# A change to a kernel

A Trainium2 kernel in raw Bass. Each change is traced through the code before it is run; then its result is given, and at the end why.

## The inputs

From the reference program:

~~~python
D_MODEL = 1024
BATCH = 1
SEQ = 512
DEPTH = 2
DEC_BATCH = 8
DEC_SEQ = 16
PAST_LEN = 128
CHUNK = 64
EPS = 1e-6
BRANCHES = 4
A_HEADS = 8
A_KV_HEADS = 2
A_GROUP = A_HEADS // A_KV_HEADS
A_HEAD_DIM = 64
WINDOW = 128
A_WIN_CHUNKS = WINDOW // CHUNK
A_SCALE = A_HEAD_DIM ** -0.5
N_BUCKETS = 32
MAX_DISTANCE = 128
POOL_WINDOWS = (2, 4, 8, 16)
POOL_GROUPS = 4
POOL_GROUP_DIM = 128
POOL_WIDTH = POOL_GROUPS * POOL_GROUP_DIM
POOL_HIST = max(POOL_WINDOWS) - 1
C_HEADS = 8
C_Q_RANK = 256
C_KV_RANK = 128
C_NOPE_DIM = 64
C_ROPE_DIM = 32
C_V_DIM = 64
C_SCALE = (C_NOPE_DIM + C_ROPE_DIM) ** -0.5
ROPE_BASE = 10000.0
Q_BLOCK = 128
CONV_WIDTH = 512
CONV_K = 31
D_FF = -(-8 * D_MODEL // (3 * 256)) * 256
IN_SIZES = (A_HEADS * A_HEAD_DIM, A_KV_HEADS * A_HEAD_DIM, A_KV_HEADS * A_HEAD_DIM, POOL_WIDTH,
            C_Q_RANK, C_KV_RANK, C_ROPE_DIM, 2 * CONV_WIDTH, BRANCHES * D_MODEL)
IN_COLS = sum(IN_SIZES)
kernel_name = 'hybrid_streaming_encoder_step'
~~~

The reference program's inputs, by name, type and shape:

~~~text
x_prompt: float32 [1, 512, 1024]
x_sample: float32 [8, 16, 1024]
cache_mla_ckv: float32 [2, 8, 128, 128]
cache_mla_kpe: float32 [2, 8, 128, 32]
cache_swa_k: float32 [2, 8, 128, 2, 64]
cache_swa_v: float32 [2, 8, 128, 2, 64]
state_pool: float32 [2, 8, 15, 512]
state_conv: float32 [2, 8, 30, 512]
norm_mix: float32 [2, 1024]
norm_ffn: float32 [2, 1024]
norm_final: float32 [1024]
w_in: float32 [2, 1024, 6816]
swa_sinks: float32 [2, 8]
rel_bias: float32 [32, 8]
w_o_a: float32 [2, 512, 1024]
w_pool: float32 [2, 4, 128, 128]
pool_scale: float32 [2, 512]
w_o_b: float32 [2, 512, 1024]
c_q_norm: float32 [2, 256]
w_uq: float32 [2, 256, 768]
c_kv_norm: float32 [2, 128]
w_uk: float32 [2, 128, 512]
w_uv: float32 [2, 128, 512]
w_o_c: float32 [2, 512, 1024]
conv_w: float32 [2, 31, 512]
conv_b: float32 [2, 512]
conv_ln_g: float32 [2, 512]
conv_ln_b: float32 [2, 512]
w_o_d: float32 [2, 512, 1024]
w_out: float32 [2, 1024, 1024]
w_ff_gate: float32 [2, 1024, 2816]
w_ff_up: float32 [2, 1024, 2816]
w_ff_down: float32 [2, 2816, 1024]
~~~

## The kernel

This version passes the check below. Parts that the changes do not touch are left out, as marked.

~~~python
import math
from contextlib import ExitStack
import concourse.bass as bass
import numpy as np
from concourse import mybir
F32 = mybir.dt.float32
F32R = mybir.dt.float32r
ACT = mybir.ActivationFunctionType
ALU = mybir.AluOpType
AX = mybir.AxisListType
P = 128
L = 2
DM = 1024
KT = DM // P
NP = 512
NB, NQ = 8, 16
NS = NB * NQ
T = NP + NS
HALF = T // 2
PT1 = NP - HALF
PAST = 128
SK = PAST + NQ
EPS = 1e-6
CHUNK = 64
NH, NKV, GRP, HD = 8, 2, 4, 64
A_SCALE = HD ** -0.5
C_SCALE = (64 + 32) ** -0.5
SKEYS = 64 + NQ
TAPS = 31
CH, PH = TAPS - 1, 15
NBUCKET = 32
RELW = 192
FF = 2816
FC = FF // P // 2
K6, K5 = 6, 5
UW = DM
BIG = float(2.0 ** 100)
V_GMIX, V_GFFN, V_CQN, V_CKVN, V_PSC, V_CB, V_LNG, V_LNB, V_CW, V_SNKP, V_SNKS, NVEC = (
    0, 8, 16, 18, 19, 23, 27, 31, 35, 159, 163, 164)
A_UNITS = 22
M_PAIRS = 4 * KT
CB = 4 * NH + NB
USES = A_UNITS // 2 + M_PAIRS + KT // 2 + 2 * (FC + KT // 2)
UNITS = A_UNITS + 2 * M_PAIRS + KT + 2 * (2 * FC + 2 * KT)
BRANCH_D, BRANCH_B, BRANCH_A, BRANCH_C = range(4)
def _bank_uses():
    u = [(("norm", 0, h), 4 + h) for h in range(2)]
    u += [(("ckvn", h), 4 + h) for h in range(2)]
    u += [(("cqn", h), 4 + h) for h in range(2)]
    u += [(("lnm", h), 4 + h) for h in range(2)]
    u += [(("lnv", h), 4 + h) for h in range(2)]
    u += [(("pool", g, h), 6 + h) for g in range(4) for h in range(2)]
    u += [(("kpe", h), 6 + h) for h in range(2)]
    u += [("ckvtok", 4), ("smptok", 5), (("vwin", 0), 6), (("vwin", 1), 7)]
# ... lines 55 to 76 left out
BANK, N_BANK_USES, BANK_TOTAL = _bank_uses()
class Signal:
    def __init__(self, sem, per_layer, credit=0):
        self.sem, self.per, self.credit = sem, per_layer, credit
    def at(self, layer, k):
        return layer * self.per + (k + self.credit)
def encoder(nc, io):
    ctx = ExitStack()
    with ctx:
        base = -(-nc.sbuf_base // 64) * 64
        def sb(name, shape, dt, offset):
            size = -(-int(np.prod(shape[1:])) * 4 // 32) * 32
            assert base + offset + size <= nc.sbuf_usable_end, (name, offset + size)
            return nc.alloc_sbuf_tensor_at(name, shape, dt, offset=base + offset), offset + size
        at = 0
        h_hi, at = sb("h_hi", [P, KT, T], F32R, at)
        h_lo, at = sb("h_lo", [P, KT, T], F32R, at)
        w_raw, w_hi, w_lo = [None] * 2, [None] * 2, [None] * 2
# ... lines 95 to 98 left out
        x, at = sb("x", [P, KT, T], F32, at)
        ident, at = sb("ident", [P, P], F32, at)
        ones, at = sb("ones", [P, P], F32, at)
        dup, at = sb("dup", [64, P], F32, at)
        cs, at = sb("cos_sin", [65, T], F32, at)
        bias_p, at = sb("bias_prompt", [P, 4, P], F32, at)
        bias_s, at = sb("bias_sample", [P, SKEYS], F32, at)
        vec, at = sb("vec", [P, NVEC], F32, at)
        gfin, at = sb("gain_final", [P, KT], F32, at)
        pinv, at = sb("pool_first", [P, 4, 16], F32, at)
        eps, at = sb("eps", [P, 1], F32, at)
        small, at = sb("small", [P, 64], F32, at)
        sg, at = sb("gate", [P, T], F32, at)
        t2a, at = sb("prod0", [P, T], F32, at)
        t2b, at = sb("prod1", [P, T], F32, at)
        t2 = [t2a, t2b]
        sq0, at = sb("square0", [P, T], F32, at)
        sq1, at = sb("square1", [P, T], F32, at)
        sq = [sq0, sq1]
        rstd, at = sb("rstd", [P, T], F32, at)
        wuq, at = sb("w_uq", [P, 2, NH * P], F32, at)
        wuk, at = sb("w_uk", [P, NH, P], F32, at)
        wuv, at = sb("w_uv", [P, NH * 64], F32, at)
        wpl, at = sb("w_pool", [P, 4, P], F32, at)
        kTs, at = sb("k_sample", [P, NB, SKEYS], F32, at)
        Vs, at = sb("v_sample", [SKEYS, NB, P], F32, at)
        ccT, at = sb("ckv_cache_t", [P, NB, PAST], F32, at)
        cct, at = sb("ckv_cache_tok", [P, NB, P], F32, at)
        kpc, at = sb("kpe_cache", [64, NB, PAST], F32, at)
        ntk, at = sb("ckv_new_tok", [NQ, NB, P], F32, at)
        R = at
# ... lines 130 to 160 left out
        S, PT = [S0, S1], [PT0, PTb]
# ... lines 162 to 170 left out
        o = R
        o_hi, o = sb("o_hi", [P, 4, T], F32R, o)
        o_lo, o = sb("o_lo", [P, 4, T], F32R, o)
        macc, o = sb("merged", [P, KT, T], F32, o)
        ost, o = sb("o_branch", [P, 4, T], F32, o)
        o = R
        f_hi, o = sb("f_hi", [P, FC, T], F32R, o)
        f_lo, o = sb("f_lo", [P, FC, T], F32R, o)
        relb, _ = sb("rel_bias_sb", [NBUCKET, NH], F32, R)
        hot, _ = sb("bucket_hot", [NBUCKET, RELW], F32, R + 64)
        relv, _ = sb("rel_values", [NH, RELW], F32, R + 64 + RELW * 4)
        G = [ctx.enter_context(nc.psum_tensor(f"gemm{s}", [P, 2, 512], F32)) for s in range(2)]
        B = {b: ctx.enter_context(nc.psum_tensor(f"side{b}", [P, 512], F32)) for b in range(4, 8)}
        def sem(name):
            return ctx.enter_context(nc.semaphore(name))
        def signal(name, per, credit=0):
            return Signal(sem(name), per, credit)
        loaded = sem("consts_loaded")
        rel_product = sem("rel_product")
        rel_copied = sem("rel_copied")
        rel_parked = sem("rel_parked")
        bias_loaded = sem("bias_loaded")
        eps_set = sem("eps_set")
        passed = {e: sem(f"waits_passed_{e}") for e in ("pool", "pe")}
        w_loaded = [signal(f"w_loaded{s}", UNITS // 2 * 16) for s in range(2)]
        w_high = signal("w_high", UNITS)
        w_split = signal("w_split", UNITS, 2)
        unit_done = signal("unit_done", UNITS, 2)
        g_free = [signal(f"gemm_read{s}", 2 * USES, 1) for s in range(2)]
        pe_step = signal("pe_row_tile", 8)
        side = signal("side_filled", N_BANK_USES)
        b_free = {b: signal(f"side_read{b}", BANK_TOTAL[b], 1) for b in range(4, 8)}
        sq_ready = signal("sq_ready", 23)
        sq_used = signal("sq_used", 18)
        rstd_ready = signal("rstd_ready", 5)
        t_ready = signal("normed_ready", 2 * KT, 1)
        hi_ready = signal("h_high", 3 * KT)
        h_ready = signal("h_split", 3 * KT, 1)
        vec_loaded = signal("vec_loaded", 16)
        wts_loaded = signal("small_weights_loaded", 64)
        cache_loaded = signal("caches_loaded", 80)
        hist_loaded = signal("hist_loaded", 32)
        hist_zeroed = signal("hist_zeroed", 2)
        conv_step = signal("conv_step", 8 * TAPS)
        ln_centred = signal("ln_centred", 3)
# ... lines 216 to 236 left out
        o_high = signal("o_high", 16)
        o_split = signal("o_split", 16)
        prod = signal("gated_product", 3 * 8)
        merged = signal("merged", M_PAIRS + 1)
        ff_high = signal("ff_high", 2 * FC)
        ff_ready = signal("ff_split", 2 * FC)
        final_t = sem("final_tile")
        final_out = [sem(f"final_out{s}") for s in range(2)]
        halves = [(0, slice(0, HALF)), (1, slice(HALF, T))]
        def stat(j, n, w=4):
            return small[:, 32 * (j % 2) + n:32 * (j % 2) + n + w]
        def awidth(j):
            return 64 if j == 0 else (P if j < 8 else SKEYS)
        def layer_of(ap, i):
            dims = " ".join("abcdef"[:len(ap.shape) - 2])
            return ap[bass.ds(i, 1)].rearrange(f"z y {dims} -> (z y) {dims}")
        def whole(t):
            return t[(slice(None),) * len(t.shape)]
        block = ctx.enter_context(nc.Block())
        def evacuated(eng, l, name):
            _, bank, k = BANK[name]
            eng.wait_ge(b_free[bank].sem, b_free[bank].at(l, k + 1))
        def read_unit(eng, l, u):
            eng.wait_ge(g_free[u % 2].sem, g_free[u % 2].at(l, 2 * (u // 2) + 2))
        @block.sync
        def _(eng):
            for dst, src in ((ident, "ident"), (ones, "ones"), (dup, "dup"), (cs, "cs"), (gfin, "g_final"),
                             (pinv, "pinv"), (relb, "rel_bias"), (hot, "hot"), (x, "x")):
                eng.dma_start(whole(dst), io[src]).then_inc(loaded, 16)
            eng.wait_ge(rel_copied, 1)
            for q in range(CHUNK // 16):
                eng.dma_start(io["rel_scr"][:, 16 * q:16 * q + 16, :],
                              relv[:, :].unsqueeze(1).to_broadcast([NH, 16, RELW])).then_inc(rel_parked, 16)
            eng.wait_ge(rel_parked, 16 * 4)
            scr = io["rel_scr"].tensor
            row, plane = RELW - 1, CHUNK * RELW
            for hh in range(2):
                eng.dma_start(bias_p[64 * hh:64 * hh + 64, :, :],
                              bass.AP(scr, hh * plane + 63, [[row, 64], [2 * plane, 4], [1, P]])).then_inc(bias_loaded, 16)
            for h in range(NH):
                eng.dma_start(bias_s[NQ * h:NQ * h + NQ, :],
                              bass.AP(scr, h * plane + 63, [[row, NQ], [1, SKEYS]])).then_inc(bias_loaded, 16)
            with eng.Fori(0, L) as l:
                def one(name):
                    return layer_of(io[name], l)
                eng.wait_ge(h_ready.sem, h_ready.at(l, 0))
                eng.wait_ge(parked.sem, parked.at(l, 0))
                eng.wait_ge(outs.sem, outs.at(l, 0))
                eng.dma_start(vec[:, :], one("vec")).then_inc(vec_loaded.sem, 16)
                eng.dma_start(wpl[:, :, :], one("w_pool")).then_inc(wts_loaded.sem, 16)
                eng.dma_start(wuq[:, :, :], one("w_uq")).then_inc(wts_loaded.sem, 16)
                eng.dma_start(wuk[64:128, :, :], one("w_uk")).then_inc(wts_loaded.sem, 16)
                eng.dma_start(wuv[:, :], one("w_uv")).then_inc(wts_loaded.sem, 16)
                def unit(index, s, src, width):
                    eng.wait_ge(w_split.sem, w_split.at(l, index - 1))
                    eng.dma_start(w_raw[s][:, 0:width], src).then_inc(w_loaded[s].sem, 16)
                with eng.Fori(0, A_UNITS // 2) as i:
                    for s in range(2):
                        unit(i * 2 + s, s, layer_of(io["ws_in"], l * A_UNITS + i * 2 + s), UW)
                eng.dma_start(kTs[:, :, 0:64], one("k_full")[:, :, 64:128]).then_inc(cache_loaded.sem, 16)
                eng.dma_start(Vs[0:64, :, :], one("v_tok")).then_inc(cache_loaded.sem, 16)
                eng.dma_start(ccT[:, :, :], one("ckv_t")).then_inc(cache_loaded.sem, 16)
                eng.dma_start(cct[:, :, :], one("ckv_tok")).then_inc(cache_loaded.sem, 16)
                eng.dma_start(kpc[:, :, :], one("kpe_t")).then_inc(cache_loaded.sem, 16)
                with eng.Fori(0, M_PAIRS) as i:
                    unit(i * 2 + A_UNITS, 0, layer_of(io["ws_gate"], l * M_PAIRS + i), UW)
                    unit(i * 2 + (A_UNITS + 1), 1, layer_of(io["ws_proj"], l * M_PAIRS + i), 4 * P)
                with eng.Fori(0, KT // 2) as i:
                    for s in range(2):
                        unit(i * 2 + (A_UNITS + 2 * M_PAIRS + s), s,
                             layer_of(io["ws_out"], l * KT + i * 2 + s), UW)
                for c in range(2):
                    u0 = A_UNITS + 2 * M_PAIRS + KT + c * (2 * FC + 2 * KT)
                    with eng.Fori(0, FC) as i:
                        unit(i * 2 + u0, 0, layer_of(io["ws_fg"], l * 2 * FC + c * FC + i), UW)
                        unit(i * 2 + (u0 + 1), 1, layer_of(io["ws_fu"], l * 2 * FC + c * FC + i), UW)
                    with eng.Fori(0, KT) as i:
                        unit(i * 2 + (u0 + 2 * FC), 0, layer_of(io["ws_d6"], l * 2 * KT + c * KT + i), K6 * P)
                        unit(i * 2 + (u0 + 2 * FC + 1), 1, layer_of(io["ws_d5"], l * 2 * KT + c * KT + i), K5 * P)
            eng.wait_ge(outs.sem, outs.at(L, 0))
            eng.wait_ge(parked.sem, parked.at(L, 0))
            for s in range(2):
                eng.wait_ge(final_out[s], 16 * KT // 2)
        @block.gpsimd
        def _(eng):
            eng.sem_inc(w_split.sem, w_split.credit)
            with eng.Fori(0, L) as l:
                def split(pair, s, width):
                    eng.wait_ge(w_loaded[s].sem, w_loaded[s].at(l, pair * 16 + 16))
                    eng.wait_ge(unit_done.sem, unit_done.at(l, pair * 2 + (s - 1)))
                    eng.sem_inc(passed["pool"], 1)
                    eng.tensor_copy(w_hi[s][:, 0:width], w_raw[s][:, 0:width]).then_inc(w_high.sem, 1)
                    eng.wait_ge(w_high.sem, w_high.at(l, pair * 2 + (s + 1)))
                    eng.tensor_tensor(w_lo[s][:, 0:width], w_raw[s][:, 0:width],
                                      w_hi[s][:, 0:width].bitcast(F32), ALU.subtract).then_inc(w_split.sem, 1)
                def pairs(first, count, w0, w1):
                    with eng.Fori(0, count) as i:
                        split(i + first, 0, w0)
                        split(i + first, 1, w1)
                pairs(0, A_UNITS // 2, UW, UW)
                pairs(A_UNITS // 2, M_PAIRS, UW, 4 * P)
                pairs(A_UNITS // 2 + M_PAIRS, KT // 2, UW, UW)
                for c in range(2):
                    p0 = A_UNITS // 2 + M_PAIRS + KT // 2 + c * (FC + KT)
                    pairs(p0, FC, UW, UW)
                    pairs(p0 + FC, KT, K6 * P, K5 * P)
        @block.tensor
        def _(eng):
            eng.sem_inc(unit_done.sem, unit_done.credit)
            eng.wait_ge(loaded, 16 * 9)
            eng.matmul(B[7][0:NH, 0:RELW], relb[:, :], hot[:, :], start=True, stop=True).then_inc(rel_product, 1)
            eng.wait_ge(rel_copied, 1)
            def products(dst, s, kk, hi, lo, first=True, last=True, ready=None):
                for k in range(kk):
                    if ready:
                        ready(k)
                    wh, wl = w_hi[s][:, k * P:(k + 1) * P], w_lo[s][:, k * P:(k + 1) * P]
                    for part, (w, r) in enumerate(((wh, hi), (wh, lo), (wl, hi))):
                        for hf, cols in halves:
                            mm = eng.matmul(dst[:, hf, 0:HALF], w, r[:, k, cols],
                                            start=first and k == 0 and part == 0,
                                            stop=last and k == kk - 1 and part == 2)
                return mm
            def layer_norm_sum(l, a, sq0_index):
                for k in range(KT):
                    eng.wait_ge(sq_ready.sem, sq_ready.at(l, sq0_index + k + 1))
                    for hf, cols in halves:
                        if k == 0:
                            fill(l, ("norm", a, hf))
                        mm = eng.matmul(B[4 + hf][:, 0:HALF], ones[:, :], sq[(sq0_index + k) % 2][:, cols],
                                        start=(k == 0), stop=(k == KT - 1))
                        if k == KT - 1 and hf == 0:
                            mm.then_inc(side.sem, 1)
                    if k < KT - 1:
                        mm.then_inc(sq_used.sem, 1)
                mm.then_inc(side.sem, 1)
            def fill(l, name):
                _, bank, k = BANK[name]
                eng.wait_ge(b_free[bank].sem, b_free[bank].at(l, k))
                return B[bank]
            with eng.Fori(0, L) as l:
                def weights(index):
                    eng.wait_ge(w_split.sem, w_split.at(l, index + 1))
                def psum(s, use):
                    eng.wait_ge(g_free[s].sem, g_free[s].at(l, 2 * use))
                layer_norm_sum(l, 0, 0)
                def h_tile(first):
                    return lambda k: eng.wait_ge(h_ready.sem, h_ready.at(l, first + k + 1))
                for i in range(1):
                    for s in range(2):
                        weights(s)
                        psum(s, 0)
                        products(G[s], s, KT, h_hi, h_lo, ready=h_tile(0)).then_inc(unit_done.sem, 1)
                with eng.Fori(1, A_UNITS // 2) as i:
                    for s in range(2):
                        weights(i * 2 + s)
                        psum(s, i)
                        products(G[s], s, KT, h_hi, h_lo).then_inc(unit_done.sem, 1)
                def colsum(name, tiles, waits, square=None):
                    for n, tile in enumerate(tiles):
                        waits(n)
                        for hf, cols in halves:
                            if n == 0:
                                fill(l, (name, hf))
                            mm = eng.matmul(B[4 + hf][:, 0:HALF], ones[:, :], tile[:, cols],
                                            start=(n == 0), stop=(n == len(tiles) - 1))
                            if n == len(tiles) - 1:
                                mm.then_inc(side.sem, 1)
                        if square is not None and n < len(tiles) - 1:
                            mm.then_inc(sq_used.sem, 1)
                def sq_tiles(first, n):
                    return [sq[(first + k) % 2] for k in range(n)], \
                        lambda k: eng.wait_ge(sq_ready.sem, sq_ready.at(l, first + k + 1))
                colsum("ckvn", *sq_tiles(8, 1), square=True)
                colsum("cqn", *sq_tiles(9, 2), square=True)
                eng.wait_ge(conv_step.sem, conv_step.at(l, 8 * TAPS))
                colsum("lnm", [y[:, t, :] for t in range(4)], lambda n: None)
                colsum("lnv", *sq_tiles(11, 4), square=True)
                for g in range(4):
                    eng.wait_ge(pooled.sem, pooled.at(l, g + 1))
                    if g == 0:
                        eng.wait_ge(wts_loaded.sem, wts_loaded.at(l, 64))
                    for hf, cols in halves:
                        bank = fill(l, ("pool", g, hf))
                        eng.matmul(bank[:, 0:HALF], wpl[:, g, :], pld[:, cols], start=True, stop=True)\
                           .then_inc(side.sem, 1)
                eng.wait_ge(kpe_rot.sem, kpe_rot.at(l, 1))
# ... lines 424 to 429 left out
                for t in range(4):
                    mm = eng.transpose(bank[:, t * P:(t + 1) * P], ckvT[:, t * P:(t + 1) * P], ident[:, :])
                mm.then_inc(side.sem, 1)
                bank = fill(l, "smptok")
                eng.transpose(bank[:, 0:P], ckvT[:, NP:T], ident[:, :])
                read_unit(eng, l, 17)
                eng.transpose(bank[:, P:2 * P], vT[:, NP:T], ident[:, :]).then_inc(side.sem, 1)
                for n in (1, 2, 3, 0, 4, 5, 6, 7):
# ... lines 438 to 442 left out
                    if n in (0, 7):
                        mm.then_inc(side.sem, 1)
                def a_scores(j):
                    bank, w = fill(l, ("As", j)), awidth(j)
                    if j >= 8:
                        eng.sem_inc(passed["pe"], 1)
                    for c in range(4):
                        for kv in range(2):
                            part = slice(64 * kv, 64 * kv + 64)
                            if j < 8:
                                if c // 2 != kv:
                                    continue
                                if c == 2:
                                    mm.then_inc(pe_step.sem, 1)
                                    eng.wait_ge(pe_step.sem, pe_step.at(l, j + 1))
                                    eng.sem_inc(passed["pe"], 1)
# ... lines 459 to 461 left out
                            else:
                                b = 4 * (j - 8) + c
                                mm = eng.matmul(bank[part, c * w:(c + 1) * w],
                                                qT[part, 4 * NP + 64 * b:4 * NP + 64 * b + 64],
                                                kTs[part, b, :], start=True, stop=True)
                    mm.then_inc(side.sem, 1)
                def a_values(j):
                    w = awidth(j)
# ... lines 470 to 473 left out
                    for c in range(4):
                        mm = eng.transpose(bank[0:w, c * P:(c + 1) * P], S[j % 2][:, c * w:(c + 1) * w], ident[:, :])
                    mm.then_inc(side.sem, 1)
                    evacuated(eng, l, ("At", j))
                    bank = fill(l, ("Av", j))
                    if j == 0:
                        eng.sem_inc(passed["pe"], 1)
                    for kv in range(2):
# ... lines 482 to 485 left out
                        else:
                            for c in range(4):
                                mm = eng.matmul(bank[part, 64 * c:64 * c + 64], Vs[:, 4 * (j - 8) + c, part],
                                                PT[j % 2][0:w, P * c + 64 * kv:P * c + 64 * kv + 64],
                                                start=True, stop=True)
                    mm.then_inc(side.sem, 1)
                read_unit(eng, l, 16)
                for u in range(18, 22):
# ... lines 494 to 508 left out
                for h in range(NH):
                    for hf, cols in halves:
                        bank = fill(l, ("Cq", h, hf))
                        for k in range(2):
                            mm = eng.matmul(bank[:, 0:HALF], wuq[:, k, h * P:(h + 1) * P], cq[:, k, cols],
                                            start=(k == 0), stop=(k == 1))
                        mm.then_inc(side.sem, 1)
                    for hf, cols in halves:
                        bank = fill(l, ("Cl", h, hf))
                        eng.matmul(bank[:, 0:HALF], wuk[64:128, h, :], qn[64:128, cols], start=True, stop=True)\
                           .then_inc(side.sem, 1)
                    def scores(i):
                        bank, w = fill(l, ("Cs", h, i)), P * (i + 1)
                        q = slice(P * i, P * i + P)
                        eng.matmul(bank[:, 0:w], qlat[:, q], ckvT[:, 0:w], start=True, stop=False)
                        if i:
                            eng.matmul(bank[:, 0:P * i], qpe[0:64, q], kpeT[0:64, 0:P * i], start=False, stop=False)
                        eng.matmul(bank[:, P * i:w], qpe[:, q], kpeT[:, P * i:w], start=False, stop=True)\
                           .then_inc(side.sem, 1)
                    def turn(i):
                        eng.wait_ge(c_norm.sem, c_norm.at(l, 4 * h + i + 1))
                        bank = fill(l, ("Ct", h, i))
                        for k in range(i + 1):
                            mm = eng.transpose(bank[:, k * P:(k + 1) * P], S[i % 2][:, k * P:(k + 1) * P], ident[:, :])
                        mm.then_inc(side.sem, 1)
                    def values(i):
                        evacuated(eng, l, ("Ct", h, i))
                        if i == 0:
                            fill(l, ("Cv", h))
                        for k in range(i + 1):
                            mm = eng.matmul(B[6][:, i * P:(i + 1) * P], ctok[:, k, :], PT[i % 2][:, k * P:(k + 1) * P],
                                            start=(k == 0), stop=(k == i))
                        return mm
# ... lines 542 to 560 left out
                def s_scores(b):
                    bank = fill(l, ("Ss", b))
                    new = slice(NP + NQ * b, NP + NQ * (b + 1))
                    ql = qls[:, b, :, :].rearrange("p h q -> p (h q)")
                    qp = qps[:, b, :, :].rearrange("p h q -> p (h q)")
                    eng.matmul(bank[:, 0:PAST], ql, ccT[:, b, :], start=True, stop=False)
                    eng.matmul(bank[:, 0:PAST], qp, kpc[:, b, :], start=False, stop=True)
                    eng.matmul(bank[:, PAST:PAST + NQ], ql, ckvT[:, new], start=True, stop=False)
                    eng.matmul(bank[:, PAST:PAST + NQ], qp, kpeT[0:64, new], start=False, stop=True)\
                       .then_inc(side.sem, 1)
                s_scores(0)
                for b in range(NB):
# ... lines 573 to 578 left out
                    evacuated(eng, l, ("St", b))
                    bank = fill(l, ("Sv", b))
                    eng.matmul(bank[:, 0:P], cct[:, b, :], PT[b % 2][:, 0:P], start=True, stop=False)
                    eng.matmul(bank[:, 0:P], ntk[:, b, :], PT[b % 2][0:NQ, P:2 * P], start=False, stop=True)\
                       .then_inc(side.sem, 1)
                evacuated(eng, l, ("Sv", NB - 2))
                evacuated(eng, l, ("Sv", NB - 1))
                bank = fill(l, "Su")
                for h in range(NH):
                    part = slice(64 * (h % 2), 64 * (h % 2) + 64)
                    mm = eng.matmul(bank[part, (h // 2) * P:(h // 2 + 1) * P], wuv[:, 64 * h:64 * h + 64],
                                    oTs[:, h, :], start=True, stop=True)
                mm.then_inc(side.sem, 1)
                for br in range(4):
                    def o_tile(k):
                        eng.wait_ge(o_split.sem, o_split.at(l, 4 * br + k + 1))
                    with eng.Fori(0, KT) as m:
                        unit = m * 2 + (A_UNITS + 2 * KT * br)
                        weights(unit)
                        psum(0, m + (A_UNITS // 2 + KT * br))
                        products(G[0], 0, KT, h_hi, h_lo).then_inc(unit_done.sem, 1)
                        weights(unit + 1)
                        psum(1, m + (A_UNITS // 2 + KT * br))
                        products(G[1], 1, 4, o_hi, o_lo, ready=o_tile).then_inc(unit_done.sem, 1)
                u0, p0 = A_UNITS + 2 * M_PAIRS, A_UNITS // 2 + M_PAIRS
                for m in range(KT):
                    weights(u0 + m)
                    psum(m % 2, p0 + m // 2)
                    products(G[m % 2], m % 2, KT, h_hi, h_lo, ready=h_tile(KT) if m == 0 else None)\
                        .then_inc(unit_done.sem, 1)
                layer_norm_sum(l, 1, 15)
                for c in range(2):
                    u0 = A_UNITS + 2 * M_PAIRS + KT + c * (2 * FC + 2 * KT)
                    p0 = A_UNITS // 2 + M_PAIRS + KT // 2 + c * (FC + KT // 2)
                    with eng.Fori(0, FC) as i:
                        eng.wait_ge(h_ready.sem, h_ready.at(l, 3 * KT))
                        for s in range(2):
                            weights(i * 2 + (u0 + s))
                            psum(s, i + p0)
                            products(G[s], s, KT, h_hi, h_lo).then_inc(unit_done.sem, 1)
                    for m in range(KT):
                        for s, (k0, kk) in enumerate(((0, K6), (K6, K5))):
                            weights(u0 + 2 * FC + 2 * m + s)
                            if s == 0:
                                psum(m % 2, p0 + FC + m // 2)
                            products(G[m % 2], s, kk, f_hi[:, k0:k0 + kk, :], f_lo[:, k0:k0 + kk, :],
                                     first=(s == 0), last=(s == 1),
                                     ready=(lambda k: eng.wait_ge(ff_ready.sem, ff_ready.at(l, FC * c + k0 + k + 1)))
                                     if m == 0 else None).then_inc(unit_done.sem, 1)
            layer_norm_sum(L, 0, 0)
        def filled(eng, l, name):
            eng.wait_ge(side.sem, side.at(l, BANK[name][0]))
            return B[BANK[name][1]]
        def freed(name):
            return b_free[BANK[name][1]].sem
        def heads(ap):
            return ap.rearrange("p (h q) -> p h q", q=NQ)
        @block.scalar
        def _(eng):
            for b in range(4, 8):
                eng.sem_inc(b_free[b].sem, 1)
            eng.sem_inc(parked.sem, 1)
            eng.sem_inc(outs.sem, 1)
            eng.wait_ge(eps_set, 1)
            eng.wait_ge(loaded, 16 * 9)
            def squares(l, n, tile, ready, used):
                for k in range(n):
                    if k >= 2:
                        eng.wait_ge(sq_used.sem, sq_used.at(l, used + k - 1))
                    tile_ready(k)
                    eng.activation(sq[(ready + k) % 2][:, :], tile(k), ACT.Square).then_inc(sq_ready.sem, 1)
            def stds(l, name, width):
                for hf, cols in halves:
                    bank = filled(eng, l, name(hf))
                    eng.activation(rstd[:, cols], bank[:, 0:HALF], ACT.Sqrt, bias=eps[:, :], scale=1.0 / width)\
                       .then_inc(freed(name(hf)), 1)
            def h_high(l, first):
                for k in range(KT):
                    eng.wait_ge(t_ready.sem, t_ready.at(l, (first and KT) + k + 1))
                    eng.activation(h_hi[:, k, :], t2[k % 2][:, :], ACT.Copy).then_inc(hi_ready.sem, 1)
            def x_ready(l):
                for s in range(2):
                    eng.wait_ge(g_free[s].sem, g_free[s].at(l, 0))
            with eng.Fori(0, L) as l:
# ... lines 663 to 673 left out
                def take(u):
                    eng.wait_ge(unit_done.sem, unit_done.at(l, u + 1))
                    return G[u % 2], g_free[u % 2].sem
                for i in range(4):
# ... lines 678 to 695 left out
                eng.dma_start(out("o_pool_s"), pbs[:, :, :, NQ:NQ + PH].rearrange("p g b t -> p (g b) t"))\
                   .then_inc(outs.sem, 16)
                def copy_unit(u, dst, rows=P):
                    g, free = take(u)
                    for hf, cols in halves:
                        eng.activation(dst[0:rows, cols], g[0:rows, hf, 0:HALF], ACT.Copy).then_inc(free, 1)
                copy_unit(12, ckvT)
                copy_unit(13, kper, 64)
# ... lines 704 to 734 left out
                def tile_ready(k):
                    if k < 3:
                        eng.wait_ge(ln_centred.sem, ln_centred.at(l, k + 1))
                    else:
                        evacuated(eng, l, ("lnm", 0))
                        evacuated(eng, l, ("lnm", 1))
# ... lines 741 to 749 left out
                for g in range(4):
                    eng.wait_ge(parked.sem, parked.at(l, 16 * (1 + g)))
                    for hf, cols in halves:
                        bank = filled(eng, l, ("pool", g, hf))
                        eng.activation(sq[g % 2][:, cols], bank[:, 0:HALF], ACT.Copy,
                                       scale=vec[:, V_PSC + g:V_PSC + g + 1]).then_inc(freed(("pool", g, hf)), 1)
                    evacuated(eng, l, ("pool", g, 0))
                    evacuated(eng, l, ("pool", g, 1))
# ... lines 758 to 783 left out
                def a_exps(j):
                    w = 4 * awidth(j)
                    eng.wait_ge(a_shift.sem, a_shift.at(l, j + 1))
                    eng.activation(S[j % 2][:, 0:w], S[j % 2][:, 0:w], ACT.Exp).then_inc(a_exp.sem, 1)
                    eng.wait_ge(a_sinkd.sem, a_sinkd.at(l, j + 1))
                    eng.activation(stat(j, 4), stat(j, 4), ACT.Exp).then_inc(a_esink.sem, 1)
# ... lines 790 to 812 left out
                def c_exp(n, name, w):
                    eng.wait_ge(c_nmax.sem, c_nmax.at(l, n + 1))
                    bank = filled(eng, l, name)
                    eng.activation(S[n % 2][:, 0:w], bank[:, 0:w], ACT.Exp, bias=stat(n, 16, 1), scale=C_SCALE,
                                   accum_out=stat(n, 17, 1)).then_inc(freed(name), 1)
                for h in range(NH):
# ... lines 819 to 823 left out
                    def turn(i):
                        bank, w = filled(eng, l, ("Ct", h, i)), P * (i + 1)
                        eng.activation(PT[i % 2][:, 0:w], bank[:, 0:w], ACT.Copy).then_inc(freed(("Ct", h, i)), 1)
# ... lines 827 to 835 left out
                    eng.wait_ge(parked.sem, parked.at(l, 16 * (10 + h)))
                    eng.activation(oc[part, :], bank[part, :], ACT.Copy).then_inc(freed(("Cu", h)), 1)
                    evacuated(eng, l, ("Cu", h))
                    eng.dma_start(io["o_park"][BRANCH_C][part, h // 2, 0:NP], oc[part, :]).then_inc(parked.sem, 16)
                c_exp(4 * NH, ("Ss", 0), SK)
                for b in range(NB):
# ... lines 842 to 856 left out
                for br in range(4):
# ... lines 858 to 861 left out
                    if br:
                        eng.wait_ge(unit_done.sem, unit_done.at(l, A_UNITS + 2 * KT * br))
                    for k in range(4):
                        eng.activation(o_hi[:, k, :], ost[:, k, :], ACT.Copy).then_inc(o_high.sem, 1)
                    with eng.Fori(0, KT) as m:
                        eng.wait_ge(unit_done.sem, unit_done.at(l, m * 2 + (A_UNITS + 2 * KT * br + 1)))
                        eng.wait_ge(g_free[1].sem, g_free[1].at(l, m * 2 + 2 * (A_UNITS // 2 + KT * br)))
                        for hf, cols in halves:
                            eng.activation(sg[:, cols], G[0][:, hf, 0:HALF], ACT.Sigmoid).then_inc(g_free[0].sem, 1)
                eng.wait_ge(unit_done.sem, unit_done.at(l, A_UNITS + 2 * M_PAIRS))
                for k in range(KT):
                    eng.wait_ge(merged.sem, merged.at(l, 3 * KT + k + 2))
                    eng.activation(h_hi[:, k, :], macc[:, k, :], ACT.Copy).then_inc(hi_ready.sem, 1)
                def tile_ready(k):
                    p0 = A_UNITS // 2 + M_PAIRS
                    eng.wait_ge(g_free[k % 2].sem, g_free[k % 2].at(l, 2 * (p0 + k // 2) + 2))
# ... lines 878 to 881 left out
                for c in range(2):
                    u0 = A_UNITS + 2 * M_PAIRS + KT + c * (2 * FC + 2 * KT)
                    p0 = A_UNITS // 2 + M_PAIRS + KT // 2 + c * (FC + KT // 2)
                    with eng.Fori(0, FC) as i:
                        eng.wait_ge(unit_done.sem, unit_done.at(l, i * 2 + (u0 + 1)))
                        eng.wait_ge(g_free[1].sem, g_free[1].at(l, i * 2 + 2 * p0))
                        for hf, cols in halves:
# ... lines 889 to 901 left out
        def _(eng):
# ... lines 903 to 910 left out
            def scaled(l, n, name):
                evacuated(eng, l, name(0))
                evacuated(eng, l, name(1))
                eng.reciprocal(rstd[:, :], rstd[:, :]).then_inc(rstd_ready.sem, 1)
                eng.wait_ge(rstd_ready.sem, rstd_ready.at(l, n + 1))
            def norm_tiles(l, a, gain):
                def low(k):
                    n = 2 * KT * a + k
                    eng.wait_ge(hi_ready.sem, hi_ready.at(l, n + 1))
                    eng.tensor_tensor(h_lo[:, k, :], t2[k % 2][:, :], h_hi[:, k, :].bitcast(F32), ALU.subtract)\
                       .then_inc(h_ready.sem, 1)
# ... lines 922 to 929 left out
            with eng.Fori(0, L) as l:
# ... lines 931 to 935 left out
                def glu(i):
                    eng.wait_ge(unit_done.sem, unit_done.at(l, 2 * i + 2))
                    read_unit(eng, l, 2 * i)
                    g = G[1]
                    eng.tensor_tensor(cvp[:, i, CH:CH + HALF], sg[:, 0:HALF], g[:, 0, 0:HALF], ALU.mult)\
                       .then_inc(g_free[1].sem, 1)
                    eng.tensor_tensor(cvp[:, i, CH + HALF:CH + NP], sg[:, HALF:NP], g[:, 1, 0:PT1], ALU.mult)
                    eng.tensor_tensor(cvs[:, i, :, CH:CH + NQ], heads(sg[:, NP:T]), heads(g[:, 1, PT1:HALF]), ALU.mult)\
                       .then_inc(g_free[1].sem, 1)
                def conv(first, last):
                    for n in range(first, last):
                        i, tap, sample = n // (2 * TAPS), n % (2 * TAPS) // 2, n % 2
# ... lines 948 to 994 left out
                def chained(ins):
                    return ins.then_inc(pool_step.sem, 1)
                for g in range(4):
                    src = (pbp[:, g, :], pbs[:, g, :, :])
                    for lev in range(g + 1):
# ... lines 1000 to 1005 left out
                        eng.tensor_tensor(dst[1][:, :, first:], src[1][:, :, first:],
                                          src[1][:, :, first - sh:PH + NQ - sh], ALU.add).then_inc(pool_step.sem, 1)
                        step += 2
                        src = (dst[0][:, :], dst[1][:, :, :])
# ... lines 1010 to 1013 left out
                    eng.scalar_tensor_tensor(pld[:, 0:NP], src[0][:, PH:PH + NP], w, pbp[:, g, PH:PH + NP],
                                             ALU.mult, ALU.subtract).then_inc(pool_step.sem, 1)
                    eng.scalar_tensor_tensor(heads(pld[:, NP:T]), src[1][:, :, PH:PH + NQ], w, pbs[:, g, :, PH:PH + NQ],
                                             ALU.mult, ALU.subtract).then_inc(pool_step.sem, 1)
                    step += 2
                    eng.wait_ge(pool_step.sem, pool_step.at(l, step))
# ... lines 1020 to 1032 left out
                def a_front(j):
# ... lines 1034 to 1050 left out
                    eng.tensor_tensor(s, s, mx.unsqueeze(2).to_broadcast([P, 4, w]), ALU.subtract)\
                       .then_inc(a_shift.sem, 1)
                    eng.tensor_tensor(sd, sink, mx, ALU.subtract).then_inc(a_sinkd.sem, 1)
                def fr(j):
                    return 0 if j == 0 else 2 + 5 * (j - 1)
                def bk(j):
                    return fr(j + 1) + 2 if j < 9 else fr(9) + 2 + 3
# ... lines 1058 to 1075 left out
                def c_front(n, name, w):
                    bank = filled(eng, l, name)
                    eng.tensor_reduce(stat(n, 16, 1), bank[:, 0:w], AX.X, ALU.max, negate=True).then_inc(c_step.sem, 1)
                    eng.wait_ge(c_step.sem, c_step.at(l, c_order[("f", n)]))
                    eng.tensor_scalar(stat(n, 16, 1), stat(n, 16, 1), C_SCALE, None, ALU.mult).then_inc(c_nmax.sem, 1)
                def c_back(n, name, w):
                    evacuated(eng, l, name)
                    eng.reciprocal(stat(n, 18, 1), stat(n, 17, 1)).then_inc(c_step.sem, 1)
                    eng.wait_ge(c_step.sem, c_step.at(l, c_order[("b", n)]))
                    eng.tensor_scalar(S[n % 2][:, 0:w], S[n % 2][:, 0:w], stat(n, 18, 1), None, ALU.mult)\
                       .then_inc(c_norm.sem, 1)
# ... lines 1087 to 1119 left out
                for br in range(4):
# ... lines 1121 to 1128 left out
                    with eng.Fori(0, KT) as m:
                        eng.wait_ge(unit_done.sem, unit_done.at(l, m * 2 + (A_UNITS + 2 * KT * br + 2)))
                        eng.wait_ge(g_free[0].sem, g_free[0].at(l, m * 2 + (2 * p0 + 2)))
                        acc = macc[:, bass.ds(m, 1), :].rearrange("p a t -> p (a t)")
# ... lines 1133 to 1138 left out
                for k in range(KT):
                    eng.wait_ge(hi_ready.sem, hi_ready.at(l, KT + k + 1))
                    eng.tensor_tensor(h_lo[:, k, :], macc[:, k, :], h_hi[:, k, :].bitcast(F32), ALU.subtract)\
                       .then_inc(h_ready.sem, 1)
                def add_to_x(unit, m, use):
                    eng.wait_ge(unit_done.sem, unit_done.at(l, unit + 1))
                    for hf, cols in halves:
                        eng.tensor_tensor(x[:, m, cols], G[m % 2][:, hf, 0:HALF], x[:, m, cols], ALU.add)\
                           .then_inc(g_free[m % 2].sem, 1)
# ... lines 1148 to 1151 left out
                for c in range(2):
                    u0 = A_UNITS + 2 * M_PAIRS + KT + c * (2 * FC + 2 * KT)
                    p0 = A_UNITS // 2 + M_PAIRS + KT // 2 + c * (FC + KT // 2)
                    with eng.Fori(0, FC) as i:
                        eng.wait_ge(unit_done.sem, unit_done.at(l, i * 2 + (u0 + 2)))
                        eng.wait_ge(g_free[0].sem, g_free[0].at(l, i * 2 + (2 * p0 + 2)))
                        for hf, cols in halves:
# ... lines 1159 to 1162 left out
                        eng.tensor_tensor(f_lo[:, bass.ds(i, 1), :], t2[0][:, :].unsqueeze(1),
                                          f_hi[:, bass.ds(i, 1), :].bitcast(F32), ALU.subtract).then_inc(ff_ready.sem, 1)
                        eng.wait_ge(ff_ready.sem, ff_ready.at(l, i + (FC * c + 1)))
                    for m in range(KT):
# ... lines 1167 to 1173 left out
OUTPUTS = {
# ... lines 1175 to 1178 left out
def buckets():
    rel = np.arange(RELW) - 127
    n = np.abs(rel)
    nf = np.maximum(n, 1).astype(np.float32)
    big = 8 + (np.log(nf / np.float32(8)) / np.float32(math.log(16)) * np.float32(8)).astype(np.int32)
    b = np.where(rel > 0, 16, 0) + np.where(n < 8, n, np.minimum(big, 15))
    return (b[None, :] == np.arange(NBUCKET)[:, None]).astype(np.float32)
def rotary():
    pos = np.concatenate([np.arange(NP), np.tile(PAST + np.arange(NQ), NB)]).astype(np.float32)
    inv = (np.float32(10000.0) ** (-np.arange(16, dtype=np.float32) / np.float32(16))).astype(np.float32)
    ang = (pos[None, :] * inv[:, None]).astype(np.float32)
    cos, sin = np.cos(ang), np.sin(ang)
    first = (np.arange(T) // CHUNK % 2 == 0).astype(np.float32)[None]
    return np.concatenate([cos, cos, -sin, sin, first]).astype(np.float32)
def lay_out(d):
    c = np.ascontiguousarray
    cat = np.concatenate
    def fm(a):
        s = a.shape
        return a.reshape(*s[:-2], s[-2] // P, P, s[-1]).swapaxes(-3, -2)
    def unit(w):
        return fm(w).reshape(L, P, -1)
    def tiles(w):
        return np.stack([unit(w[:, :, P * m:P * m + P]) for m in range(w.shape[2] // P)], 1)
# ... lines 1203 to 1222 left out
    def cols(a):
        return a.reshape(L, -1, P).swapaxes(1, 2)
# ... lines 1225 to 1231 left out
    def kv(a):
        return a.reshape(L, NB, PAST, P).transpose(0, 3, 1, 2)
    kpt = d["cache_mla_kpe"].transpose(0, 3, 1, 2)
    cnt = np.minimum(2 ** (np.arange(4) + 1)[:, None], np.arange(16)[None, :] + 1).astype(np.float32)
    out = {
# ... lines 1237 to 1260 left out
        "dup": np.tile(np.eye(32, dtype=np.float32), (2, 4)),
# ... lines 1262 to 1265 left out
def kernel(**inputs):
# ... lines 1267 to 1270 left out
    io = {k: nc.dram_tensor(f"in_{k}", v.shape, F32, kind="ExternalInput").ap() for k, v in arrays.items()}
    for k, shape in OUTPUTS.items():
        io[k] = nc.dram_tensor(k, shape, F32, kind="ExternalOutput").ap()
    io["rel_scr"] = nc.dram_tensor("rel_scr", (NH, CHUNK, RELW), F32, kind="Internal").ap()
    io["o_park"] = nc.dram_tensor("o_park", (4, P, 4, T), F32, kind="Internal").ap()
# ... lines 1276 to 1278 left out
    def win(a):
        return a.transpose(0, 2, 3, 1).reshape(L, -1, P, NKV, HD)
    def hist(a, b, n):
        return a.reshape(L, P, 4, b, n).transpose(0, 3, 4, 2, 1).reshape(L, b, n, 4 * P)
# ... lines 1283 to 1291 left out
~~~

## The check

Each version is built for the chip and then run in the instruction-level simulator with its race detector on. The run must end, and the outputs must be finite and agree with the reference within bounds. A version can fail by a data race, a semaphore race, a deadlock, NaN or inf, wrong values, a read of memory that it has not written, or a refusal by the build. The simulator fills memory that was never written with NaN and refuses most reads of bytes that still belong to an earlier tile. The race detector takes semaphore waits and drains, with what follows from them, as order. Queue order serves between TensorE's matmuls and transposes, except in the row-tile case below; on another engine it does not order a compute instruction's write after an earlier compute instruction's read, whatever the distance. It also counts as data races, when nothing orders them, two engines on one PSUM bank and 32-partition quadrant, reads included; two matmuls from different row tiles of one tiling mode into one bank and quadrant; and two Pool instructions in which different Q7 cores both read or both write the same 16 partitions, the cores being counted from each operand's start partition. A wait on an engine's compute instruction covers its earlier compute instructions. Most reads of SBUF or PSUM bytes last written under another tensor's name are refused, padding included.

## Change 1, to the kernel above

~~~diff
--- before.py
+++ after.py
@@ -33,6 +33,7 @@
 FF = 2816
 FC = FF // P // 2
 K6, K5 = 6, 5
+CUT = 3
 UW = DM
 BIG = float(2.0 ** 100)
 V_GMIX, V_GFFN, V_CQN, V_CKVN, V_PSC, V_CB, V_LNG, V_LNB, V_CW, V_SNKP, V_SNKS, NVEC = (
@@ -193,8 +194,9 @@
         eps_set = sem("eps_set")
         passed = {e: sem(f"waits_passed_{e}") for e in ("pool", "pe")}
         w_loaded = [signal(f"w_loaded{s}", UNITS // 2 * 16) for s in range(2)]
-        w_high = signal("w_high", UNITS)
-        w_split = signal("w_split", UNITS, 2)
+        w_high = signal("w_high", 2 * UNITS)
+        w_split = signal("w_split", 2 * UNITS, 4)
+        part_done = signal("part_done", UNITS, 2)
         unit_done = signal("unit_done", UNITS, 2)
         g_free = [signal(f"gemm_read{s}", 2 * USES, 1) for s in range(2)]
         pe_step = signal("pe_row_tile", 8)
@@ -252,6 +254,8 @@
             return ap[bass.ds(i, 1)].rearrange(f"z y {dims} -> (z y) {dims}")
         def whole(t):
             return t[(slice(None),) * len(t.shape)]
+        def parts(width):
+            return slice(0, CUT * P), slice(CUT * P, width)
         block = ctx.enter_context(nc.Block())
         def evacuated(eng, l, name):
             _, bank, k = BANK[name]
@@ -288,7 +292,7 @@
                 eng.dma_start(wuk[64:128, :, :], one("w_uk")).then_inc(wts_loaded.sem, 16)
                 eng.dma_start(wuv[:, :], one("w_uv")).then_inc(wts_loaded.sem, 16)
                 def unit(index, s, src, width):
-                    eng.wait_ge(w_split.sem, w_split.at(l, index - 1))
+                    eng.wait_ge(w_split.sem, w_split.at(l, index * 2 - 2))
                     eng.dma_start(w_raw[s][:, 0:width], src).then_inc(w_loaded[s].sem, 16)
                 with eng.Fori(0, A_UNITS // 2) as i:
                     for s in range(2):
@@ -323,12 +327,14 @@
             with eng.Fori(0, L) as l:
                 def split(pair, s, width):
                     eng.wait_ge(w_loaded[s].sem, w_loaded[s].at(l, pair * 16 + 16))
-                    eng.wait_ge(unit_done.sem, unit_done.at(l, pair * 2 + (s - 1)))
-                    eng.sem_inc(passed["pool"], 1)
-                    eng.tensor_copy(w_hi[s][:, 0:width], w_raw[s][:, 0:width]).then_inc(w_high.sem, 1)
-                    eng.wait_ge(w_high.sem, w_high.at(l, pair * 2 + (s + 1)))
-                    eng.tensor_tensor(w_lo[s][:, 0:width], w_raw[s][:, 0:width],
-                                      w_hi[s][:, 0:width].bitcast(F32), ALU.subtract).then_inc(w_split.sem, 1)
+                    for part, cols in enumerate(parts(width)):
+                        done = unit_done if part else part_done
+                        eng.wait_ge(done.sem, done.at(l, pair * 2 + (s - 1)))
+                        eng.sem_inc(passed["pool"], 1)
+                        eng.tensor_copy(w_hi[s][:, cols], w_raw[s][:, cols]).then_inc(w_high.sem, 1)
+                        eng.wait_ge(w_high.sem, w_high.at(l, pair * 4 + (2 * s + part + 1)))
+                        eng.tensor_tensor(w_lo[s][:, cols], w_raw[s][:, cols],
+                                          w_hi[s][:, cols].bitcast(F32), ALU.subtract).then_inc(w_split.sem, 1)
                 def pairs(first, count, w0, w1):
                     with eng.Fori(0, count) as i:
                         split(i + first, 0, w0)
@@ -343,11 +349,14 @@
         @block.tensor
         def _(eng):
             eng.sem_inc(unit_done.sem, unit_done.credit)
+            eng.sem_inc(part_done.sem, part_done.credit)
             eng.wait_ge(loaded, 16 * 9)
             eng.matmul(B[7][0:NH, 0:RELW], relb[:, :], hot[:, :], start=True, stop=True).then_inc(rel_product, 1)
             eng.wait_ge(rel_copied, 1)
-            def products(dst, s, kk, hi, lo, first=True, last=True, ready=None):
+            def products(l, unit, dst, s, kk, hi, lo, first=True, last=True, ready=None):
                 for k in range(kk):
+                    if k in (0, CUT):
+                        eng.wait_ge(w_split.sem, w_split.at(l, unit * 2 + (2 if k else 1)))
                     if ready:
                         ready(k)
                     wh, wl = w_hi[s][:, k * P:(k + 1) * P], w_lo[s][:, k * P:(k + 1) * P]
@@ -356,6 +365,8 @@
                             mm = eng.matmul(dst[:, hf, 0:HALF], w, r[:, k, cols],
                                             start=first and k == 0 and part == 0,
                                             stop=last and k == kk - 1 and part == 2)
+                    if k == CUT - 1:
+                        mm.then_inc(part_done.sem, 1)
                 return mm
             def layer_norm_sum(l, a, sq0_index):
                 for k in range(KT):
@@ -375,8 +386,6 @@
                 eng.wait_ge(b_free[bank].sem, b_free[bank].at(l, k))
                 return B[bank]
             with eng.Fori(0, L) as l:
-                def weights(index):
-                    eng.wait_ge(w_split.sem, w_split.at(l, index + 1))
                 def psum(s, use):
                     eng.wait_ge(g_free[s].sem, g_free[s].at(l, 2 * use))
                 layer_norm_sum(l, 0, 0)
@@ -384,14 +393,12 @@
                     return lambda k: eng.wait_ge(h_ready.sem, h_ready.at(l, first + k + 1))
                 for i in range(1):
                     for s in range(2):
-                        weights(s)
                         psum(s, 0)
-                        products(G[s], s, KT, h_hi, h_lo, ready=h_tile(0)).then_inc(unit_done.sem, 1)
+                        products(l, s, G[s], s, KT, h_hi, h_lo, ready=h_tile(0)).then_inc(unit_done.sem, 1)
                 with eng.Fori(1, A_UNITS // 2) as i:
                     for s in range(2):
-                        weights(i * 2 + s)
                         psum(s, i)
-                        products(G[s], s, KT, h_hi, h_lo).then_inc(unit_done.sem, 1)
+                        products(l, i * 2 + s, G[s], s, KT, h_hi, h_lo).then_inc(unit_done.sem, 1)
                 def colsum(name, tiles, waits, square=None):
                     for n, tile in enumerate(tiles):
                         waits(n)
@@ -594,17 +601,14 @@
                         eng.wait_ge(o_split.sem, o_split.at(l, 4 * br + k + 1))
                     with eng.Fori(0, KT) as m:
                         unit = m * 2 + (A_UNITS + 2 * KT * br)
-                        weights(unit)
                         psum(0, m + (A_UNITS // 2 + KT * br))
-                        products(G[0], 0, KT, h_hi, h_lo).then_inc(unit_done.sem, 1)
-                        weights(unit + 1)
+                        products(l, unit, G[0], 0, KT, h_hi, h_lo).then_inc(unit_done.sem, 1)
                         psum(1, m + (A_UNITS // 2 + KT * br))
-                        products(G[1], 1, 4, o_hi, o_lo, ready=o_tile).then_inc(unit_done.sem, 1)
+                        products(l, unit + 1, G[1], 1, 4, o_hi, o_lo, ready=o_tile).then_inc(unit_done.sem, 1)
                 u0, p0 = A_UNITS + 2 * M_PAIRS, A_UNITS // 2 + M_PAIRS
                 for m in range(KT):
-                    weights(u0 + m)
                     psum(m % 2, p0 + m // 2)
-                    products(G[m % 2], m % 2, KT, h_hi, h_lo, ready=h_tile(KT) if m == 0 else None)\
+                    products(l, u0 + m, G[m % 2], m % 2, KT, h_hi, h_lo, ready=h_tile(KT) if m == 0 else None)\
                         .then_inc(unit_done.sem, 1)
                 layer_norm_sum(l, 1, 15)
                 for c in range(2):
@@ -613,15 +617,13 @@
                     with eng.Fori(0, FC) as i:
                         eng.wait_ge(h_ready.sem, h_ready.at(l, 3 * KT))
                         for s in range(2):
-                            weights(i * 2 + (u0 + s))
                             psum(s, i + p0)
-                            products(G[s], s, KT, h_hi, h_lo).then_inc(unit_done.sem, 1)
+                            products(l, i * 2 + (u0 + s), G[s], s, KT, h_hi, h_lo).then_inc(unit_done.sem, 1)
                     for m in range(KT):
                         for s, (k0, kk) in enumerate(((0, K6), (K6, K5))):
-                            weights(u0 + 2 * FC + 2 * m + s)
                             if s == 0:
                                 psum(m % 2, p0 + FC + m // 2)
-                            products(G[m % 2], s, kk, f_hi[:, k0:k0 + kk, :], f_lo[:, k0:k0 + kk, :],
+                            products(l, u0 + 2 * FC + 2 * m + s, G[m % 2], s, kk, f_hi[:, k0:k0 + kk, :], f_lo[:, k0:k0 + kk, :],
                                      first=(s == 0), last=(s == 1),
                                      ready=(lambda k: eng.wait_ge(ff_ready.sem, ff_ready.at(l, FC * c + k0 + k + 1)))
                                      if m == 0 else None).then_inc(unit_done.sem, 1)
~~~

### Trace

1. Hunks in order.
   - `CUT = 3` is a new constant.
   - `w_high` and `w_split` become `2 * UNITS` per layer, `w_split` credit goes 2 to 4, and `part_done` is a new signal (`UNITS`, credit 2).
   - `parts(width)` gives columns 0:384 and 384:width.
   - The sync `unit` threshold becomes `index * 2 - 2`.
   - Pool `split` now works on two column parts of `w_hi[s]`, `w_lo[s]`, `w_raw[s]`.
   - TensorE adds the `part_done` credit, `products` waits inside its k loop and increments `part_done` at k = 2, and `weights` is removed.
   - Every printed call of `products` receives `l` and a unit index.

2. Constants. FC = 2816/128/2 = 11. UNITS = 22 + 64 + 8 + 2·(22 + 16) = 170. Each layer therefore makes 340 increments of `w_high`, 340 of `w_split` and 170 of `part_done`. Every `split` call makes exactly two passes, which fits 340. The final `w_split` is 4 + 680 = 684, well below what `w_loaded` already reaches (170/2·16·2 = 2720).

3. Does the load overwrite raw weights still being split? `eng.wait_ge(w_split.sem, w_split.at(l, index * 2 - 2))`. For index 0 in layer 0 the threshold is 2 and for index 1 it is 4; the Pool credit of 4 meets both. For index 2 it is 2 + 4 = 6: credit plus the two subtracts of unit 0, the previous user of slot 0. For index 100 it is 202: credit plus 198, which is units 0 to 98 complete. In layer 1, index 0 needs 340 + 2 = 342: credit plus 338, so units 0 to 168, and 168 is the last user of slot 0. Index 1 needs 344, which is unit 169. Pool's earlier copies are covered by the wait on its later subtract. Closed by that line.

4. `w_loaded`. The DMA for unit n+2 is issued only after both subtracts of unit n, and those follow `w_loaded[s].at(l, pair * 16 + 16)`. So two loads never share one semaphore in flight, and the wait needs the full 16 of its load. The Trainium skill's DMA page warns that only the full count proves all data landed; that holds. Part 1 has no `w_loaded` wait of its own, but it follows part 0's in the same Pool stream, and that load filled the whole `0:width`.

5. Pool against itself. For unit n = 2·pair + s and part p, the copy raises `w_high` to 2n + p + 1, and the wait is `pair * 4 + (2 * s + part + 1)`, the same number. Trip one gives 1, 2, 3, 4; pair 50 gives 201 to 204; layer 1 starts at 341. The subtract therefore reads a finished `w_hi` part. The GPSIMD page of the Trainium skill warns that consecutive Pool instructions are no barrier between cores. Does the part 1 copy touch what the part 0 subtract is still using? It writes `w_hi[s][:, 384:width]` while the subtract reads and writes columns 0:384. The bytes are disjoint, and all operands start at partition 0, so each core keeps its own 16 partitions.

6. Can part 0 of unit n be overwritten while TensorE reads unit n−2? Pool waits for `part_done.at(l, pair * 2 + (s - 1))`, which is n − 1 + 2. Units 0 and 1 need 1 and 2, met by the credit. Unit 2 needs 3: credit plus unit 0's increment. That increment is on `mm` after both inner loops at `k == CUT - 1`, so on part 2, half 1 of k = 2, the last reader of columns 256:384 in `w_lo`. The TensorE page states that matmuls start and complete in program order, so the earlier readers of 0:384 are done as well. For layer 1 unit 0 the threshold is 170 + 1 = 171, credit plus 169 increments, up to unit 168. Closed.

7. Is the increment made exactly once per unit? The kk values are 8, 4, 6 and 5; all exceed 3, so k = 2 occurs once and is never the last k. `mm` at k = 2 therefore does not also carry `unit_done`. Calls per layer: 22 + 64 + 8 + 2·(22 + 16) = 170. The down projection makes two calls per m, kk 6 and 5, matching its two units.

8. Part 1 waits for `unit_done`, threshold n − 1 + 2, so unit n−2 is fully read before columns 384 onward change. Is Pool's earlier subtract of n−2, which read `w_hi` and wrote `w_lo`, ordered before the new copy and subtract? TensorE had waited on `w_split` 2(n−2)+1 before its part 0 matmuls and 2(n−2)+2 before the rest. The chain Pool subtract, TensorE, `part_done` or `unit_done`, Pool orders both parts.

9. Does TensorE read before the split is complete? `w_split.at(l, unit * 2 + (2 if k else 1))`: unit 0 waits for 5 at k = 0, and for 6 at k = 3. Unit 86 (a gated pair already past, first of `ws_out`) waits for 177 and 178. Layer 1's last unit, 169, waits for 340 + 339 + 4 = 683 and for 684. Tiles k = 0 to 2 use columns 0:384 and tile 3 starts at 384, exactly the cut. Widths 512, 640, 768 and 1024 all leave a nonempty part 1, and the highest tiles read are 4, 5, 6 and 8 wide, so no unwritten column is read. The k = 3 wait precedes `ready(k)` and all of that tile's matmuls.

10. Unit indices passed: `s`, `i * 2 + s`, `unit` and `unit + 1`, `u0 + m`, `i * 2 + (u0 + s)`, `u0 + 2 * FC + 2 * m + s`. Each equals the argument of the removed `weights` call beside it. Slot parity agrees, because every base (22, 86, 94, 132) is even.

11. Waits moved: `psum` now precedes the weight wait. Can that cycle? The `psum` threshold depends on ScalarE and VectorE reads of an earlier use of G; those need earlier `unit_done`, already issued. Pool part 0 of n needs only k = 2 of n−2, and part 1 needs the end of n−2. TensorE at n−2 needs only the splits of n−2, which precede those of n on Pool. Every edge points to an older unit, so no deadlock.

12. Waiting inside an accumulation group: does a start flag from elsewhere intrude? TensorE issues nothing else between k = 2 and k = 3, and readers of G are held back until `unit_done`. The start and stop expressions are unchanged, so the same products are summed in the same order.

13. Semaphore order. `part_done` is incremented only by TensorE, once as a credit at the head and then by ordered matmuls; `w_split` and `w_high` only by Pool. No second engine can meet a wait. Between two `w_split` increments lies the wait on a later Pool copy, so they are ordered. `passed["pool"]` has no waiter in the printed lines and still follows each new wait before its copy.

14. Legality. Column slices at 384·4 = 1536 bytes are element-aligned; `w_hi` keeps its F32R writer and its bitcast read. Pool touches SBUF only. One more semaphore is added, with no SBUF growth. The left-out lines of `a_scores` and `a_values` lie outside the weight stream; whether some unseen line calls `weights` cannot be seen, but the printed calls already total all 170 units.

15. Weighing. No fault was reached. The riskiest new access is Pool's copy into `w_hi[s][:, 0:384]` while TensorE still multiplies columns 384 onward of the same slot. It is closed by `if k == CUT - 1: mm.then_inc(part_done.sem, 1)` together with the part 0 wait. The residual doubt is in unseen lines and expression handling such as `index * 2 - 2`. The forecast is a pass.

Verdict before the run: it passes the check (chance of passing: 91 in 100).

### Result

The version passed the check.

## Why change 1 passed

A near version failed with a data race:

~~~text
RaceCondition: Single-core race (core 0)
WRITE(w_hi1_55) without proper synchronization with prior op READ(w_hi1_55) which is PE instruction #3911, but this WRITE is only synchronized with PE instructions through #3907.
Prior Instruction I-3277 :  PE Matmult out=[dt.float32@gemm1_set+512:[[1024, 128], [1, 320]]] in=[dt.float32r@o_lo_119_set+1600:[[2560, 128], [1, 320]], dt.float32r@w_hi1_55_set+256:[[1024, 128], [1, 128]]] start_tensor_calc=False stop_tensor_calc=False tile_size=(128, 128) tile_position=(0, 0) 
Current Instruction I-719 :  PL TensorCopy out=[dt.float32r@w_hi1_55_set:[[1024, 128], [1, 512]]] in=[dt.float32@w_raw1_54_set:[[1024, 128], [1, 512]]]  update:S[w_high]++1
~~~

From that version to this one:

~~~diff
--- before.py
+++ after.py
@@ -34,4 +34,5 @@
 FC = FF // P // 2
 K6, K5 = 6, 5
+CUT = 3
 UW = DM
 BIG = float(2.0 ** 100)
@@ -255,6 +256,5 @@
             return t[(slice(None),) * len(t.shape)]
         def parts(width):
-            mid = -(-(width // P) // 2) * P
-            return slice(0, mid), slice(mid, width)
+            return slice(0, CUT * P), slice(CUT * P, width)
         block = ctx.enter_context(nc.Block())
         def evacuated(eng, l, name):
@@ -355,7 +355,6 @@
             eng.wait_ge(rel_copied, 1)
             def products(l, unit, dst, s, kk, hi, lo, first=True, last=True, ready=None):
-                mid = -(-kk // 2)
                 for k in range(kk):
-                    if k in (0, mid):
+                    if k in (0, CUT):
                         eng.wait_ge(w_split.sem, w_split.at(l, unit * 2 + (2 if k else 1)))
                     if ready:
@@ -367,5 +366,5 @@
                                             start=first and k == 0 and part == 0,
                                             stop=last and k == kk - 1 and part == 2)
-                    if k == mid - 1:
+                    if k == CUT - 1:
                         mm.then_inc(part_done.sem, 1)
                 return mm
~~~

The easiest place to break is Pool's part 0 write into `w_hi[s]` while TensorE is still inside the previous unit of that slot, because units differ in width. `return slice(0, CUT * P), slice(CUT * P, width)` makes part 0 columns 0:384 for every unit. `if k == CUT - 1:` puts the `part_done` increment on the last matmul that reads those columns, whatever kk is.

The near version cut at half of each unit's own width. A kk = 4 unit signalled after k = 1, with columns 0:256 read. The next unit in slot 1, likely the step from unit 85 to unit 87, was 1024 wide, so its part 0 was 0:512. That is the `TensorCopy` of 512 columns to `w_hi1_55`.

The unordered read is at `+256` with `o_lo` at `+1600`, which is 2·640 + 320: k = 2, second half, the `(wh, lo)` product. It is the fourth matmul after the k = 1 group, which fits 3911 against 3907. The kk = 5 or 6 units followed by 1024-wide ones would break the same way (not run).

The deciding rule comes from the code and the message: a `part_done` count covers only the matmuls up to its increment, so the columns it releases must contain those rewritten next.

On a chip. No chip run of this version is shown, and a pass in the simulator leaves that open.

The trace in hindsight. The forecast was right. Step 6 decided it, with step 9's match of tiles to columns: part 0 is 0:384 in every unit, and `part_done` follows its last reader. Neither step said that the columns released by one unit must contain part 0 of the next unit in its slot, even where the widths differ, which is what the near version shows, but the fixed numbers they used close it. Recounted: 170 units and 340 split parts per layer; `w_split` waits 5 and 6, 177 and 178, 683 and 684; load waits 342 and 344; `part_done` wait 171. Step 14 left open whether an unseen line calls `weights`, and step 15 the handling of `index * 2 - 2`; the pass settles both for the build and simulator.

To carry over. When a slot's release is split into parts and successive users of the slot have different widths, check the columns that the earlier unit's signal covers against the columns that the next unit's first write touches, at each change of width.
